# A change to a kernel

A Trainium2 kernel in raw Bass. Each change is traced through the code before it is run; then its result is given, and at the end why.

## The inputs

From the reference program:

~~~python
D_MODEL = 1024
BATCH = 1
SEQ = 512
DEPTH = 2
N_MIXERS = 2
HEAD_DIM = 64
N_HEADS = D_MODEL // HEAD_DIM
N_KV_HEADS = N_HEADS // 4
GROUP = N_HEADS // N_KV_HEADS
Q_DIM = N_HEADS * HEAD_DIM
KV_DIM = N_KV_HEADS * HEAD_DIM
QKV_DIM = Q_DIM + 2 * KV_DIM
WINDOW = 128
BLOCK = 128
ROT_DIM = HEAD_DIM // 4
ROPE_THETA = 500000.0
CONV_CH = D_MODEL
CONV_WIDTH = 31
D_FF = 2816
FFN_RES_WEIGHT = 0.5
NORM_EPS = 1e-6
LN_EPS = 1e-5
N_ATTN_LAYERS = (DEPTH + 1) // 2
N_CONV_LAYERS = DEPTH // 2
kernel_name = "hybrid_swa_sink_conformer_conv_macaron"
_drawn_inputs = setup_inputs
def setup_inputs(seed: int = 0) -> dict:
    key = jax.random.key(seed)
    ks = jax.random.split(key, 20)
    def nrm(k, shape, scale):
        return jax.random.normal(k, shape, jnp.float32) * scale
    na, nc = N_ATTN_LAYERS, N_CONV_LAYERS
    return {
        "x": nrm(ks[0], (BATCH, SEQ, D_MODEL), 1.0),
        "norm_pre": 1.0 + nrm(ks[1], (DEPTH, 3, D_MODEL), 0.05),
        "norm_post": 1.0 + nrm(ks[2], (DEPTH, 3, D_MODEL), 0.05),
        "w_ffn_in": nrm(ks[3], (DEPTH, 2, D_MODEL, 2 * D_FF), D_MODEL ** -0.5),
        "w_ffn_out": nrm(ks[4], (DEPTH, 2, D_FF, D_MODEL), D_FF ** -0.5),
        "attn_w_qkv": nrm(ks[5], (na, D_MODEL, QKV_DIM), D_MODEL ** -0.5),
        "attn_b_qkv": nrm(ks[6], (na, QKV_DIM), 0.02),
        "attn_w_o": nrm(ks[7], (na, Q_DIM, D_MODEL), Q_DIM ** -0.5),
        "attn_b_o": nrm(ks[8], (na, D_MODEL), 0.02),
        "attn_sinks": nrm(ks[9], (na, N_HEADS), 0.5),
        "conv_w_pw1": nrm(ks[10], (nc, D_MODEL, 2 * CONV_CH), D_MODEL ** -0.5),
        "conv_b_pw1": nrm(ks[11], (nc, 2 * CONV_CH), 0.02),
        "conv_w_dw": nrm(ks[12], (nc, CONV_WIDTH, CONV_CH), CONV_WIDTH ** -0.5),
        "conv_b_dw": nrm(ks[13], (nc, CONV_CH), 0.02),
        "conv_ln_g": 1.0 + nrm(ks[14], (nc, CONV_CH), 0.05),
        "conv_ln_b": nrm(ks[15], (nc, CONV_CH), 0.02),
        "conv_w_pw2": nrm(ks[16], (nc, CONV_CH, D_MODEL), CONV_CH ** -0.5),
        "conv_b_pw2": nrm(ks[17], (nc, D_MODEL), 0.02),
    }
def setup_inputs(seed=0):
    import zlib
    import numpy as np
    out = dict(_drawn_inputs(seed))
    spreads = {}
    factors = {'attn_sinks': 3.917, 'conv_b_pw1': 4.851, 'conv_ln_b': 5.182, 'conv_b_pw2': 3.273}
    for name, (base, spread) in spreads.items():
        noise = np.random.default_rng([zlib.crc32(name.encode()), seed]).standard_normal(out[name].shape)
        drawn = base * np.exp(spread * noise) if base else spread * noise
        out[name] = __import__('jax').numpy.asarray(drawn.astype(out[name].dtype))
    for name, factor in factors.items():
        out[name] = (out[name] * factor).astype(out[name].dtype)
    return out
~~~

## The kernel

This version passes the check below. Parts that the changes do not touch are left out, as marked.

~~~python
from contextlib import ExitStack
import numpy as np
import concourse.bass as bass
from concourse import mybir
F32 = mybir.dt.float32
F32R = mybir.dt.float32r
BF16 = mybir.dt.bfloat16
ALU = mybir.AluOpType
ACT = mybir.ActivationFunctionType
AX = mybir.AxisListType
P = 128
D = 1024
T = 512
KD = D // P
FF = 2816
KF = FF // P
FFN_GROUPS = (8, 8, 6)
HEADS, KV, HD = 16, 4, 64
GROUP = HEADS // KV
ROT, THETA = HD // 4, 500000.0
NB = T // P
CW = 31
RING = 4
BLK = 8
SLOT = BLK * P
EPS, LN_EPS = 1e-6, 1e-5
PH = 4
NT = T // PH
GC = P // PH
GROUPS = P // GC
SHIFTS = (CW - 2 + PH) // PH + 1
PAD = SHIFTS - 1
TAPS = SHIFTS * PH
EARLY = 4
SUBS = 6
HALF_WEIGHT = (0, 2, 3, 5)
FFN_SLOTS = 2 * KF + KD * len(FFN_GROUPS)
QKV_SLOTS, DOWN_SLOTS, PW1_SLOTS = 12, KD, 2 * KD
FFN0 = 0
QKV = FFN0 + FFN_SLOTS
WO = QKV + QKV_SLOTS
# ... lines 42 to 46 left out
SLOTS = FFN3 + FFN_SLOTS
# ... lines 48 to 53 left out
N_COLS = _at
def head_of(cp, b, cc):
    c = 2 * cp + cc
    return (2 * (c // GROUP) + b) * GROUP + c % GROUP
def build_program(nc, stream, xT, cols_in, rope_c, rope_s, perm_in, ident_in, ident_b_in, mask_in, taps_in, conv_in,
                  u_dram, z_dram, outT):
    ctx = ExitStack()
    with ctx:
        def sb(name, shape, dt=F32):
            return ctx.enter_context(nc.sbuf_tensor(name, shape, dt))
        def sem(name):
            return ctx.enter_context(nc.semaphore(name))
        h = sb("h_resid", [P, KD, T])
        x_hi, x_lo = sb("x_hi", [P, KD, T], F32R), sb("x_lo", [P, KD, T], F32R)
        a_hi, a_lo = sb("a_hi", [P, BLK, T], F32R), sb("a_lo", [P, BLK, T], F32R)
        f = sb("f_out", [P, KD, T])
        raw = sb("w_raw", [P, RING, SLOT])
        w_hi, w_lo = sb("w_hi", [P, RING, SLOT], F32R), sb("w_lo", [P, RING, SLOT], F32R)
        G, U = sb("gate_tmp", [P, 2, T]), sb("up_tmp", [P, 2, T])
        ss = sb("sum_sq", [P, T])
        sq = sb("sq_tmp", [P, 2, T])
        r_pre = sb("r_pre", [P, T])
        cols = sb("cols", [P, N_COLS])
        rc, rs = sb("rope_cos", [P, T]), sb("rope_sin", [P, T])
        perm, ident = sb("rope_perm", [P, P]), sb("ident", [P, P])
        ident_b, mask = sb("ident_b", [P, P], BF16), sb("mask", [P, 2, 2 * P], BF16)
        ones = sb("ones", [P, P])
        eps, tiny = sb("eps", [P, 2]), sb("tiny", [P, 2])
        qT = sb("qT", [P, KD, T])
        kT = sb("kT", [P, 2, T])
        V = sb("V", [P, NB, KV * HD])
        r_col, root_col = sb("r_col", [P, NB]), sb("root_col", [P, NB])
        mx, m_row, neg_m = sb("mx", [P, 2, 4]), sb("m_row", [P, 4]), sb("neg_m", [P, 2, 4])
        sink_in, sink_e = sb("sink_in", [P, 2, 4]), sb("sink_e", [P, 2, 4])
        row_sum, den = sb("row_sum", [P, 2, 4]), sb("den", [P, 4])
        fv = f[:, :, :].rearrange("p a n -> p (a n)")
        prob = [fv[:, i * 1024:(i + 1) * 1024].rearrange("p (j k) -> p j k", j=4) for i in range(2)]
        probT = [fv[:, 2048 + i * 1024:2048 + (i + 1) * 1024].rearrange("p (kb c) -> p kb c", kb=2)
                 for i in range(2)]
        Vf = V[:, :, :].rearrange("p a n -> p (a n)")
        u = [Vf[:, i * T:(i + 1) * T] for i in range(2)]
        ug = sb("u_groups", [P, 2, GROUPS, PAD + NT])
        taps = sb("taps", [P, 2, GROUPS, SHIFTS, PH])
        conv_c = sb("conv_consts", [P, GC + P + KD * GROUPS])
        same_c, same_q, b_dw = conv_c[:, 0:GC], conv_c[:, GC:GC + P], conv_c[:, GC + P:]
        extra = sb("tap_matrix", [P, SHIFTS * P])
        flat = (fv[:, i * SHIFTS * P:(i + 1) * SHIFTS * P] for i in range(KD * T // (SHIFTS * P)))
        mats = [m.rearrange("p (m c q) -> p m c q", m=SHIFTS, c=GC) for m in (*flat, extra[:, :])]
        kf = kT[:, :, :].rearrange("p a n -> p (a n)")
        zg = [z.rearrange("p (g n) -> p g n", g=GROUPS) for z in (kf[:, 0:T], kf[:, T:2 * T], rc[:, :], rs[:, :])]
        zsq = [z.rearrange("p (g n) -> p g n", g=GROUPS) for z in (G[:, 0, :], U[:, 0, :], ss[:, :])]
        m0, dl, var = sb("mean_early", [P, NT]), sb("mean_rest", [P, NT]), sb("var", [P, NT])
        dl_sq, std = m0, var
        early = sq[:, 0, :].rearrange("p (j n) -> p j n", j=EARLY)
        dl_diag, std_diag = G[:, 1, :], U[:, 1, :]
        y = qT
        diag = sq[:, 0, :].rearrange("p (t c) -> p t c", t=NB)
        bank = [ctx.enter_context(nc.psum_tensor(f"bank{i}", [P, T], F32)) for i in range(8)]
        STAT, BCAST = bank[4], bank[5]
        OUT_BANKS = 0, 1, 2, 3
        PE_OUT = len(OUT_BANKS)
        gains = [G[:, :, :].rearrange("p a n -> p (a n)")[:, k * P:(k + 1) * P] for k in range(PE_OUT)]
        def keys(n):
            return 2 * P if n else P
        def scored(out, n):
            return out[:, 0:2 * keys(n)].rearrange("p (c k) -> p c k", c=2)
        def v_out(t):
            return bank[2 + t // 2][:, t % 2 * 2 * P:(t % 2 + 1) * 2 * P]
        s_raw = [sem(f"raw_loaded{i}") for i in range(RING)]
        s_h0 = [sem(f"x_loaded{k}") for k in range(KD)]
# ... lines 124 to 131 left out
        s_half = sem("post_gain_halved")
        s_xhi, s_x = sem("x_hi_ready"), sem("x_ready")
        s_hsq, s_hacc = sem("h_squared"), sem("h_sq_added")
        s_fsq, s_facc = sem("f_squared"), sem("f_sq_added")
        s_h = sem("h_updated")
        s_stat, s_root, s_diag = sem("sum_sq_done"), sem("root_done"), sem("rms_inverted")
        s_bc, s_rpre = sem("rms_broadcast"), sem("r_pre_ready")
        s_act, s_prod, s_ahi, s_a = sem("gate_activated"), sem("gate_times_up"), sem("a_hi_ready"), sem("a_ready")
        s_dve = sem("vector_chain")
        s_qb, s_perm, s_rope = sem("qk_biased"), sem("qk_permuted"), sem("qk_rotated")
        s_v = sem("v_ready")
        s_qk, s_m, s_exp, s_p = sem("scores_ready"), sem("max_ready"), sem("exp_done"), sem("probs_ready")
        s_t, s_ta, s_tb = sem("probs_transposed"), sem("probT_prev"), sem("probT_own")
        s_pv, s_ohi, s_o = sem("pv_done"), sem("o_hi_ready"), sem("o_ready")
        s_sig, s_u = sem("gate_sigmoid"), sem("u_ready")
        s_taps = [sem(f"taps_loaded{i}") for i in range(2)]
        s_ud = [sem(f"u_in_dram{i}") for i in range(2)]
        s_ug = [sem(f"u_groups_loaded{i}") for i in range(2)]
        s_zd = [sem(f"z_in_dram{i}") for i in range(4)]
        s_y = [sem(f"y_loaded{j}") for j in range(KD)]
        s_mat, s_cv, s_zg = sem("tap_matrix_ready"), sem("group_convolved"), sem("z_groups_ready")
        s_early = sem("early_groups_added")
        s_m0mm, s_m0, s_zc = sem("early_mean_summed"), sem("early_mean_ready"), sem("z_centred")
        s_zsq, s_sqmm, s_dlmm = sem("z_squared"), sem("z_sq_summed"), sem("rest_summed")
        s_dl, s_dldiag, s_var = sem("rest_mean_ready"), sem("rest_mean_spread"), sem("var_ready")
# ... lines 157 to 162 left out
        HALVES = slice(0, T // 2), slice(T // 2, T)
        def col(name, i):
            return cols[:, COLS[name] + i:COLS[name] + i + 1]
        def blk(ring, s, k, width=P):
            return ring[:, s, k * width:(k + 1) * width]
        block = ctx.enter_context(nc.Block())
        @block.sync
        def _(sp):
            def first_slots(half, done):
                at = slice(half * SLOT // 2, (half + 1) * SLOT // 2)
                for s in range(RING):
                    sp.dma_start(raw[:, s, at], stream[s, :, at]).then_inc(done[s], 16)
            def x_chunks(k0, k1):
                for k in range(k0, k1):
                    sp.dma_start(h[:, k, :], xT[k * P:(k + 1) * P, :]).then_inc(s_h0[k], 16)
# ... lines 178 to 183 left out
            def load(n, s):
                sp.wait_ge(s_lo, n + (1 - RING))
                sp.dma_start(raw[:, s, :], stream[bass.ds(n, 1), :, :].rearrange("a p n -> p (a n)")
                             ).then_inc(s_raw[s], 16)
            def loads(turn0, turn1):
                with sp.Fori(turn0, turn1) as i:
                    for s in range(RING):
                        load(RING * i + s, s)
            def by_groups(dram, j):
                return dram[j, :, :].rearrange("(g c) (q n) -> (c q) g n", g=GROUPS, q=PH)
            def load_taps(j):
                if j >= 2:
                    sp.wait_ge(s_mat, GROUPS * (j - 1))
                sp.dma_start(taps[:, j % 2, :, :, :].rearrange("p g m q -> p (g m q)"), taps_in[j, :, :]
                             ).then_inc(s_taps[j % 2], 16)
            def store_u(j):
                sp.wait_ge(s_u, j + 1)
                sp.dma_start(u_dram[j, :, :], u[j % 2]).then_inc(s_ud[j % 2], 16)
            def load_groups(j):
                sp.wait_ge(s_ud[j % 2], 16 * (j // 2 + 1))
                if j >= 2:
                    sp.wait_ge(s_cv, GROUPS * (j - 1))
                sp.dma_start(ug[:, j % 2, :, PAD:], by_groups(u_dram, j)).then_inc(s_ug[j % 2], 16)
            def store_z(j):
                sp.wait_ge(s_zc, j + 1)
                sp.dma_start(by_groups(z_dram, j), zg[j % 4]).then_inc(s_zd[j % 4], 16)
            def load_y(j):
                sp.wait_ge(s_zd[j % 4], 16 * (j // 4 + 1))
                sp.dma_start(y[:, j, :], z_dram[j, :, :]).then_inc(s_y[j], 16)
# ... lines 213 to 250 left out
        def _(pool):
            pool.wait_ge(s_h0[KD - 1], 16)
            for dst, src in ((ident_b, ident_b_in), (ident, ident_in), (rc, rope_c), (rs, rope_s), (perm, perm_in)):
                pool.dma_start(dst[:, :], src[:, :]).then_inc(s_const, 16)
            pool.dma_start(mask[:, :, :], mask_in[:, :, :]).then_inc(s_const, 16)
            pool.dma_start(conv_c[:, :], conv_in[:, :]).then_inc(s_const, 16)
            for i in range(2):
                nc.gpsimd.memset(ug[:, i, :, 0:PAD], 0.0).then_inc(s_zeros, 1)
        CONSTS = 7 * 16
        @block.tensor
        def _(pe):
            def mm3(out, lw, lx, first, last):
                nc.tensor.matmul(out, lw[0], lx[0], start=first, stop=False)
                nc.tensor.matmul(out, lw[0], lx[1], start=False, stop=False)
                return nc.tensor.matmul(out, lw[1], lx[0], start=False, stop=last)
            def x_block(s, k, last=KD - 1):
                return mm3(bank[s][:, :], (blk(w_hi, s, k), blk(w_lo, s, k)), (x_hi[:, k, :], x_lo[:, k, :]),
                           k == 0, k == last)
            def keep_warm(count, out=7):
                for _ in range(count):
                    nc.tensor.matmul(bank[out][:, :], ident_b[:, :], mask[:, :, :], start=True, stop=True)
            def add_columns(src, first, last, blocks=range(NB)):
                for t in blocks:
                    ins = nc.tensor.matmul(STAT[:, t:t + 1], src[:, t * P:(t + 1) * P], ones[:, 0:1],
                                           start=(first and t == 0), stop=last, skip_group_check=True)
                return ins
            def broadcast():
                return nc.tensor.matmul(BCAST[:, :], ones[:, :], sq[:, 0, :],
                                        start=True, stop=True)
# ... lines 280 to 304 left out
                def columns():
                    if sub:
                        pe.wait_ge(s_root, 2 * sub)
                    pe.wait_ge(s_hacc, (KD - 2) * sub + KD - 2)
                    add_columns(f[:, 0, :], True, False)
                    pe.wait_ge(s_hsq, KD * sub + KD)
                    add_columns(f[:, KD - 1, :], False, True).then_inc(s_stat, 1)
                def spread():
                    pe.wait_ge(s_diag, 2 * sub + 1)
                    if sub:
                        pe.wait_ge(s_h, KD * sub)
                    broadcast().then_inc(s_bc, 1)
                four_slots(n0, KD, lambda k: (s_xhi, KD * sub + k + 1), lambda k: (s_x, KD * sub + k + 1),
                           columns, spread)
            def body(n, s):
                pe.wait_ge(s_lo, n + 1)
                pe.wait_ge(s_evac, n + (1 - RING))
                for k in range(KD):
                    last = x_block(s, k)
                last.then_inc(s_mm, 1)
            def bodies(n0, count):
                with pe.Fori(0, count // RING) as i:
                    for s in range(RING):
                        body(RING * i + (n0 + s), s)
            def down_slot(n, s, blocks=KD, ready=None):
                pe.wait_ge(s_lo, n + 1)
                pe.wait_ge(s_evac, n + (1 - RING))
                for k in range(blocks):
                    if ready:
                        pe.wait_ge(*ready(k))
                    last = mm3(bank[s][:, :], (blk(w_hi, s, k), blk(w_lo, s, k)),
                               (a_hi[:, k, :], a_lo[:, k, :]), k == 0, k == blocks - 1)
                last.then_inc(s_mm, 1)
            def last_slot(n, s, blocks=KD):
                pe.wait_ge(s_lo, n + 1)
                pe.wait_ge(s_evac, n + (1 - RING))
                for half, tok in enumerate(HALVES):
                    for k in range(blocks):
                        last = mm3(bank[(6, s)[half]][:, tok], (blk(w_hi, s, k), blk(w_lo, s, k)),
                                   (a_hi[:, k, tok], a_lo[:, k, tok]), k == 0, k == blocks - 1)
                    last.then_inc((s_mm0, s_mm)[half], 1)
            def down(n0, blocks, ready, final):
                turns = KD // RING
                with pe.Fori(0, turns - 1 if final else turns) as i:
                    for s in range(RING):
                        down_slot(RING * i + (n0 + s), s, blocks, ready if s == 0 else None)
                if final:
                    for s in range(RING - 1):
                        down_slot(n0 + KD - RING + s, s, blocks)
                    last_slot(n0 + KD - 1, RING - 1, blocks)
            def post_stat(sub):
# ... lines 356 to 362 left out
                pe.wait_ge(s_fsq, KD * (sub + 1))
                add_columns(sq[:, 1, :], False, True, range(NB // 2, NB)).then_inc(s_stat, 1)
                if sub == SUBS - 1:
                    pe.wait_ge(s_evac, SLOTS)
# ... lines 367 to 374 left out
            def add_residual(k0, k1):
                for k in range(k0, k1):
                    nc.tensor.matmul(bank[OUT_BANKS[k]][:, :], ident[:, :], h[:, k, :], start=True, stop=False)
            def output():
                add_residual(1, PE_OUT)
                pe.wait_ge(s_gain, 1)
                for k in range(PE_OUT):
                    pe.wait_ge(s_fn, k + 1)
                    nc.tensor.matmul(bank[OUT_BANKS[k]][:, :], gains[k], f[:, k, :], start=False, stop=True
                                     ).then_inc(s_sum, 1)
# ... lines 385 to 397 left out
            def qkv(n0, sub):
                first_body(n0, sub)
                pe.wait_ge(s_const, CONSTS)
                def permute(c):
                    pe.wait_ge(s_qb, c + 1)
                    if c >= 2:
                        pe.wait_ge(s_rope, c - 1)
                    src = kT[:, c, :] if c < 2 else qT[:, c - 2, :]
                    nc.tensor.matmul(bank[6 + c % 2][:, :], perm[:, :], src, start=True, stop=True
                                     ).then_inc(s_perm, 1)
# ... lines 408 to 412 left out
                for half in range(2):
                    n, s = n0 + 10 + half, 2 + half
                    pe.wait_ge(s_lo, n + 1)
                    for t in range(NB):
                        if half == 0 and t % 2 == 0:
                            pe.wait_ge(s_evac, n0 + 7 + t // 2)
# ... lines 419 to 442 left out
                    nc.tensor.matmul(scored(bank[(4, 0)[t % 2] + b], n), ident_b[:, :], mask[:, :, 2 * P - keys(n):],
                                     start=True, stop=False)
                for cc in range(2):
                    for b in range(2):
                        c, half = 2 * cp + cc, slice(b * HD, (b + 1) * HD)
                        last = nc.tensor.matmul(scored(bank[(4, 0)[t % 2] + b], n)[:, cc, :],
                                                qT[half, c, n * P:(n + 1) * P],
                                                kT[half, c // GROUP, (n + 1) * P - keys(n):(n + 1) * P],
                                                start=False, stop=(cc == 1))
                last.then_inc(s_qk, 1)
            def attention():
                def transposes(t):
                    if t > NB:
                        pe.wait_ge(s_ta, t - NB)
                    if t:
                        pe.wait_ge(s_tb, t)
                    if t == steps - 2:
                        keep_warm(4)
                    if 0 < t < NB:
                        keep_warm(2)
                    if t == 0:
                        pe.wait_ge(s_rope, 10)
                    pe.wait_ge(s_p, t + 1)
                    for kb in range(0 if t >= NB else 1, 2):
                        for j in range(4):
                            last = nc.tensor.transpose(bank[6 + kb][:, j * P:(j + 1) * P],
                                                       prob[t % 2][:, j, kb * P:(kb + 1) * P], ident[:, :])
                    last.then_inc(s_t, 1)
                def values(t):
                    n, cp = divmod(t, 4)
                    kc = cp // 2
                    if n:
                        pe.wait_ge(s_ta, t + 1 - NB)
                    pe.wait_ge(s_tb, t + 1)
                    if t == 0:
                        pe.wait_ge(s_v, 2)
                        pe.wait_ge(s_evac, QKV + QKV_SLOTS)
                    if t >= 2:
                        pe.wait_ge(s_o, t - 1)
                    for b in range(2):
                        for kb in range(0 if n else 1, 2):
                            kv = 2 * kc + b
                            last = nc.tensor.matmul(bank[2 + t % 2][b * HD:(b + 1) * HD, 0:2 * P],
                                                    V[:, n - 1 + kb, kv * HD:(kv + 1) * HD],
                                                    probT[t % 2][:, kb, b * 2 * P:(b + 1) * 2 * P],
                                                    start=(kb == (0 if n else 1)), stop=(kb == 1))
                    last.then_inc(s_pv, 1)
                def out_product(k0, k1):
                    for k in range(k0, k1):
# ... lines 492 to 495 left out
                        for s in range(2):
# ... lines 497 to 500 left out
                            if k == KD - 1:
                                last.then_inc(s_mm, 1)
                steps = 4 * NB
                for t in range(steps):
                    if t + 2 < steps:
# ... lines 506 to 532 left out
                def sum_groups(out, src, first, last):
                    for g in range(GROUPS):
                        ins = nc.tensor.matmul(out[:, 0:NT], same_q, src[:, g, :], start=(first and g == 0),
                                               stop=(last and g == GROUPS - 1))
                    return ins
                def sum_early():
                    pe.wait_ge(s_rpre, sub + 1)
                    for j in range(EARLY):
                        pe.wait_ge(s_early, j + 1)
                        last = nc.tensor.matmul(BCAST[:, 0:NT], same_q, early[:, j, :], start=(j == 0),
                                                stop=(j == EARLY - 1))
                    last.then_inc(s_m0mm, 1)
                def sum_rest(j):
                    pe.wait_ge(s_zc, j + 1)
                    sum_groups(BCAST, zg[j % 4], j == EARLY, j == KD - 1).then_inc(s_dlmm, 1)
                def sum_squares(j):
                    if j == 0:
                        pe.wait_ge(s_root, 2 * sub + 1)
                    pe.wait_ge(s_zsq, j + 1)
                    sum_groups(STAT, zsq[j % 3], j == 0, j == KD - 1).then_inc(s_sqmm, 1)
# ... lines 553 to 576 left out
            def layer_norm():
                pe.wait_ge(s_dldiag, 1)
                nc.tensor.matmul(bank[6][:, :], ones[:, :], dl_diag, start=True, stop=True).then_inc(s_lbc, 1)
                keep_warm(8, out=5)
                pe.wait_ge(s_ldiag, 1)
                nc.tensor.matmul(bank[7][:, :], ones[:, :], std_diag, start=True, stop=True).then_inc(s_lbc, 1)
                keep_warm(11, out=5)
                four_slots(PW2, -KD, lambda k: (s_zhi, k + 1), lambda k: (s_zlo, k + 1),
                           lambda: None, lambda: None)
                for s in range(RING - 1):
                    down_slot(PW2 + RING + s, s)
                last_slot(PW2 + KD - 1, RING - 1)
# ... lines 589 to 601 left out
        def _(act):
            def next_slot(n, s, turn):
                act.wait_ge(s_raw[s], 16 * turn + 32)
                act.wait_ge(s_mm, n + 1)
                nc.scalar.activation(w_hi[:, s, :], raw[:, s, :], ACT.Copy).then_inc(s_hi, 1)
            def x_chunk(sub, k):
                nc.scalar.activation(x_hi[:, k, :], h[:, k, :], ACT.Copy, scale=col("pre", sub * KD + k)
                                     ).then_inc(s_xhi, 1)
                nc.scalar.activation(f[:, k, :], h[:, k, :], ACT.Square).then_inc(s_hsq, 1)
            def root_of(stat_count):
                act.wait_ge(s_stat, stat_count)
                if stat_count > 1:
                    act.wait_ge(s_diag, stat_count - 1)
                nc.scalar.activation(root_col[:, :], STAT[:, 0:NB], ACT.Sqrt, bias=eps[:, 0:1], scale=1.0 / D
                                     ).then_inc(s_root, 1)
            def keep_r_pre(sub):
                act.wait_ge(s_bc, 2 * sub + 1)
                nc.scalar.activation(r_pre[:, :], BCAST[:, :], ACT.Copy).then_inc(s_rpre, 1)
            def sqrt_table():
                nc.scalar.activation(tiny[:, 0:1], eps[:, 0:1], ACT.Sqrt)
            def pair_steps(n, s, turn, q, chunk, first=False):
                if not first:
                    next_slot(n, s, turn)
                act.wait_ge(s_evac, n + 1)
                g = G[:, (s // 2) % 2, :]
                nc.scalar.activation(g, g, ACT.Silu).then_inc(s_act, 1)
                act.wait_ge(s_prod, q + 1)
                nc.scalar.activation(a_hi[:, chunk, :], U[:, (s // 2) % 2, :], ACT.Copy).then_inc(s_ahi, 1)
                next_slot(n + 1, s + 1, turn)
            def down(n0, last_of=None):
# ... lines 632 to 656 left out
            def boundary(sub, n0):
                root_of(2 * sub + 2)
                if sub == SUBS - 1:
                    for k in range(PE_OUT):
                        ins = nc.scalar.activation(gains[k], ident[:, :], ACT.Copy, scale=col("post", sub * KD + k))
                    ins.then_inc(s_gain, 1)
                    for k in range(PE_OUT):
                        act.wait_ge(s_sum, k + 1)
                        nc.scalar.activation(h[:, k, :], bank[OUT_BANKS[k]][:, :], ACT.Copy).then_inc(s_final, 1)
                    return
                next_slot(n0 - 1, RING - 1, n0 // RING - 1)
# ... lines 668 to 673 left out
            def ffn(n0, index, sub):
                n, q = n0, KF * index
                for g, chunks in enumerate(FFN_GROUPS):
                    if g == 0:
                        for p in range(2):
                            pair_steps(n + 2 * p, 2 * p, n // RING, q + p, p, first=(p == 0))
                    with act.Fori(1 if g == 0 else 0, 2 * chunks // RING) as i:
                        for p in range(2):
                            pair_steps(RING * i + (n + 2 * p), 2 * p, i + n // RING, 2 * i + (q + p),
                                       bass.ds(2 * i + p, 1))
                    n += 2 * chunks
                    down(n, sub if g == len(FFN_GROUPS) - 1 else None)
                    n += KD
                    q += chunks
                boundary(sub, n0 + FFN_SLOTS)
            def qkv(n0):
                for c in range(QKV_SLOTS):
# ... lines 691 to 693 left out
                    if 1 <= c <= 10:
                        act.wait_ge(s_evac, n)
                        dst = kT[:, c - 1, :] if c <= 2 else qT[:, c - 3, :]
                        nc.scalar.activation(dst, G[:, (c - 1) % 2, :], ACT.Identity, bias=col("b_qk", c - 1)
                                             ).then_inc(s_qb, 1)
# ... lines 699 to 703 left out
            def exps(t):
                act.wait_ge(s_m, t + 1)
                if t >= 2:
                    act.wait_ge(s_t, t - 1)
                for b in range(2):
                    for cc in range(2):
                        j = 2 * b + cc
                        nc.scalar.activation(prob[t % 2][:, j, 2 * P - keys(t // 4):],
                                             scored(bank[(4, 0)[t % 2] + b], t // 4)[:, cc, :], ACT.Exp,
                                             bias=neg_m[:, t % 2, j:j + 1], scale=HD ** -0.5,
                                             accum_out=row_sum[:, t % 2, j:j + 1])
                nc.scalar.activation(sink_e[:, t % 2, :], sink_in[:, t % 2, :], ACT.Exp).then_inc(s_exp, 1)
            def attention():
                def copy_prev(t):
                    act.wait_ge(s_t, t + 1)
                    if t >= 2:
                        act.wait_ge(s_pv, t - 1)
                    nc.scalar.activation(probT[t % 2][:, 0, :], bank[6][:, :], ACT.Copy).then_inc(s_ta, 1)
                def out_hi(t):
                    n, cp = divmod(t, 4)
                    act.wait_ge(s_pv, t + 1)
                    nc.scalar.activation(a_hi[:, 2 * cp:2 * cp + 2, n * P:(n + 1) * P],
                                         bank[2 + t % 2][:, 0:2 * P].rearrange("p (c q) -> p c q", c=2), ACT.Copy
                                         ).then_inc(s_ohi, 1)
                steps = 4 * NB
                for t in range(steps):
                    if 1 < t + 1 < steps:
                        exps(t + 1)
                    if t:
                        out_hi(t - 1)
                    if t >= NB:
                        copy_prev(t)
                out_hi(steps - 1)
            def conv(n0):
                def square(j):
                    act.wait_ge(s_zc, j + 1)
                    if j >= 3:
                        act.wait_ge(s_sqmm, j - 2)
                    nc.scalar.activation(zsq[j % 3], zg[j % 4], ACT.Square).then_inc(s_zsq, 1)
                for j in range(KD):
                    for e in range(2):
                        n = n0 + 2 * j + e
                        if n > n0:
                            next_slot(n, n % RING, n // RING)
                        if (j, e) == (KD - 1, 0):
                            act.wait_ge(s_u, KD - 1)
                            for i in range(3):
                                square(i)
                    act.wait_ge(s_evac, n + 1)
                    g = G[:, j % 2, :]
                    nc.scalar.activation(g, g, ACT.Sigmoid, bias=col("b_pw1", KD + j)).then_inc(s_sig, 1)
                sqrt_table()
                for j in range(3, KD):
                    square(j)
                act.wait_ge(s_var, 1)
                nc.scalar.activation(std[:, :], var[:, :], ACT.Sqrt, bias=eps[:, 1:2]).then_inc(s_lroot, 1)
                nc.scalar.activation(tiny[:, 1:2], eps[:, 0:1], ACT.Silu)
                for m in range(KD):
                    act.wait_ge(s_z, m + 1)
                    nc.scalar.activation(f[:, m, :].rearrange("p (n q) -> p q n", q=PH),
                                         y[:, m, :].rearrange("p (q n) -> p q n", q=PH), ACT.Silu,
                                         bias=col("ln_b", m), scale=col("ln_g", m)).then_inc(s_zact, 1)
                    act.wait_ge(s_zact, m + 1)
                    nc.scalar.activation(a_hi[:, m, :], f[:, m, :], ACT.Copy).then_inc(s_zhi, 1)
            act.wait_ge(s_ones, 1)
            sqrt_table()
            act.wait_ge(s_half, 1)
            for k in range(KD):
                act.wait_ge(s_h0[k], 16)
                x_chunk(0, k)
                if k in (0, 2):
                    at = slice(k // 2 * SLOT // 2, (k // 2 + 1) * SLOT // 2)
                    for s in range(RING):
                        act.wait_ge((s_raw0, s_raw)[k // 2][s], 16)
                        nc.scalar.activation(w_hi[:, s, at], raw[:, s, at], ACT.Copy
                                             ).then_inc((s_hi0, s_hi)[k // 2], 1)
            root_of(1)
# ... lines 781 to 794 left out
        def _(dve):
            chain = [0]
            def link(ins):
                chain[0] += 1
                ins.then_inc(s_dve, 1)
                dve.wait_ge(s_dve, chain[0])
            def next_slot(n, s):
                dve.wait_ge(s_hi, n + RING + 1)
                nc.vector.tensor_tensor(w_lo[:, s, :], raw[:, s, :], w_hi[:, s, :].bitcast(F32), ALU.subtract
                                        ).then_inc(s_lo, 1)
            def on_diagonals(done):
                link(nc.vector.reciprocal(r_col[:, :], root_col[:, :]))
                nc.vector.tensor_tensor(diag, ident[:, None, :].broadcast_to([P, NB, P]),
                                        r_col[:, :, None].broadcast_to([P, NB, P]), ALU.mult).then_inc(done, 1)
            def invert(count):
                dve.wait_ge(s_root, count)
                if count > 1:
                    dve.wait_ge(s_bc, count - 1)
                on_diagonals(s_diag)
            def x_lo_of(sub, k):
                dve.wait_ge(s_xhi, KD * sub + k + 1)
                nc.vector.scalar_tensor_tensor(out=x_lo[:, k, :], in0=h[:, k, :], scalar=col("pre", sub * KD + k),
                                               in1=x_hi[:, k, :].bitcast(F32), op0=ALU.mult, op1=ALU.subtract
                                               ).then_inc(s_x, 1)
            def add_h_square(sub, k):
                dve.wait_ge(s_hsq, KD * sub + k + 1)
                if k > 1:
                    dve.wait_ge(s_hacc, (KD - 2) * sub + k - 1)
                nc.vector.tensor_tensor(f[:, 0, :], f[:, 0, :], f[:, k, :], ALU.add).then_inc(s_hacc, 1)
            def scale_to(dst, s, n, rpre=None):
                dve.wait_ge(s_mm, n + 1)
                if rpre:
                    dve.wait_ge(s_rpre, rpre)
                nc.vector.tensor_tensor(dst, bank[s][:, :], r_pre[:, :], ALU.mult).then_inc(s_evac, 1)
# ... lines 829 to 841 left out
            def to_f(b, m, how, tok=slice(0, T)):
                if how == "set":
                    return nc.vector.tensor_copy(f[:, m, tok], bank[b][:, tok])
                if how == "add":
                    return nc.vector.tensor_tensor(f[:, m, tok], bank[b][:, tok], f[:, m, tok], ALU.add)
                return nc.vector.tensor_scalar(f[:, m, tok], bank[b][:, tok], col(how, m), None, ALU.add)
            def evacuate(n, s, m, how):
                dve.wait_ge(s_mm, n + 1)
                to_f(s, m, how).then_inc(s_evac, 1)
            def add_f_square(sub, m):
                dve.wait_ge(s_fsq, KD * sub + m + 1)
                if m > 1:
                    dve.wait_ge(s_facc, (KD - 2) * sub + m - 1)
                nc.vector.tensor_tensor(ss[:, :], ss[:, :], sq[:, m % 2, :], ALU.add).then_inc(s_facc, 1)
            def down(n0, how, last_of=None):
                if last_of is None:
# ... lines 858 to 878 left out
            def boundary(sub, n0):
# ... lines 880 to 883 left out
                def normalise(k):
                    nc.vector.tensor_tensor(f[:, k, :], f[:, k, :], BCAST[:, :], ALU.mult).then_inc(s_dve, 1)
                    chain[0] += 1
                def add_residual(k):
                    dve.wait_ge(s_dve, chain[0])
                    nc.vector.scalar_tensor_tensor(out=h[:, k, :], in0=f[:, k, :], scalar=col("post", sub * KD + k),
                                                   in1=h[:, k, :], op0=ALU.mult, op1=ALU.add).then_inc(s_h, 1)
                if sub == SUBS - 1:
                    for k in range(PE_OUT):
# ... lines 893 to 909 left out
            def ffn(n0, index, sub):
                n, q = n0, KF * index
                for g, chunks in enumerate(FFN_GROUPS):
                    if g == 0:
                        for p in range(2):
                            pair_steps(n + 2 * p, 2 * p, q + p, p, sub + 1, first=(p == 0))
                    with dve.Fori(1 if g == 0 else 0, 2 * chunks // RING) as i:
                        for p in range(2):
                            pair_steps(RING * i + (n + 2 * p), 2 * p, 2 * i + (q + p), bass.ds(2 * i + p, 1),
                                       sub + 1)
                    n += 2 * chunks
                    down(n, "add" if g else "set", sub if g == len(FFN_GROUPS) - 1 else None)
                    n += KD
                    q += chunks
                boundary(sub, n0 + FFN_SLOTS)
            def qkv(n0):
                dve.wait_ge(s_const, CONSTS)
                def rotate(c):
                    x = kT[:, c, :] if c < 2 else qT[:, c - 2, :]
                    dve.wait_ge(s_perm, c + 1)
                    nc.vector.tensor_tensor(U[:, 0, :], bank[6 + c % 2][:, :], rs[:, :], ALU.mult)
                    link(nc.vector.tensor_tensor(U[:, 1, :], x, rc[:, :], ALU.mult))
                    nc.vector.tensor_tensor(x, U[:, 0, :], U[:, 1, :], ALU.add).then_inc(s_rope, 1)
                    dve.wait_ge(s_rope, c + 1)
                after = {4: (0, 1), 5: (2, 3), 6: (4, 5), 7: (6,), 8: (7,), 9: (8,), 10: (9,)}
# ... lines 935 to 948 left out
                dve.wait_ge(s_mm, n0 + QKV_SLOTS)
                for t in range(NB):
                    nc.vector.scalar_tensor_tensor(out=V[:, t, :], in0=v_out(t),
                                                   scalar=r_col[:, t:t + 1],
                                                   in1=cols[:, COLS["b_v"]:COLS["b_v"] + 2 * P],
                                                   op0=ALU.mult, op1=ALU.add).then_inc(s_evac if t % 2 else s_v, 1)
            def maxima(t):
                n, cp = divmod(t, 4)
                i = t % 2
                sinks = cols[:, COLS["sinks"] + 4 * cp:COLS["sinks"] + 4 * cp + 4]
                dve.wait_ge(s_qk, t + 1)
                if t >= 2:
                    dve.wait_ge(s_exp, t - 1)
                for b in range(2):
                    ins = nc.vector.reduce_max(mx[:, i, 2 * b:2 * b + 2],
                                               scored(bank[(4, 0)[i] + b], n),
                                               axis=AX.X)
                link(ins)
                link(nc.vector.scalar_tensor_tensor(out=m_row[:, :], in0=mx[:, i, :], scalar=HD ** -0.5,
                                                    in1=sinks, op0=ALU.mult, op1=ALU.max))
                nc.vector.tensor_scalar(neg_m[:, i, :], m_row[:, :], -1.0, None, ALU.mult)
                nc.vector.tensor_tensor(sink_in[:, i, :], sinks, m_row[:, :], ALU.subtract).then_inc(s_m, 1)
            def normalise(t):
                i = t % 2
                dve.wait_ge(s_exp, t + 1)
                link(nc.vector.tensor_tensor(den[:, :], row_sum[:, i, :], sink_e[:, i, :], ALU.add))
                link(nc.vector.reciprocal(den[:, :], den[:, :]))
                for j in range(4):
                    at = slice(2 * P - keys(t // 4), 2 * P)
                    ins = nc.vector.tensor_scalar(prob[i][:, j, at], prob[i][:, j, at], den[:, j:j + 1], None,
                                                  ALU.mult)
                ins.then_inc(s_p, 1)
            def attention():
                def copy_own(t):
                    dve.wait_ge(s_t, t + 1)
                    if t >= 2:
                        dve.wait_ge(s_pv, t - 1)
                    nc.vector.tensor_copy(probT[t % 2][:, 1, :], bank[7][:, :]).then_inc(s_tb, 1)
                def out_lo(t):
                    n, cp = divmod(t, 4)
                    at = slice(2 * cp, 2 * cp + 2), slice(n * P, (n + 1) * P)
                    dve.wait_ge(s_ohi, t + 1)
                    nc.vector.tensor_tensor(a_lo[:, at[0], at[1]],
                                            bank[2 + t % 2][:, 0:2 * P].rearrange("p (c q) -> p c q", c=2),
                                            a_hi[:, at[0], at[1]].bitcast(F32), ALU.subtract).then_inc(s_o, 1)
                steps = 4 * NB
                for t in range(steps):
                    if t:
                        normalise(t)
                    if t + 2 < steps:
                        maxima(t + 2)
                    if t:
                        out_lo(t - 1)
                    copy_own(t)
                out_lo(steps - 1)
                next_slot(WO - 1, (WO - 1) % RING)
            def conv(n0):
                def gate(j):
                    if j >= 2:
                        dve.wait_ge(s_ud[j % 2], 16 * (j // 2))
                    dve.wait_ge(s_sig, j + 1)
                    nc.vector.scalar_tensor_tensor(out=u[j % 2].rearrange("p (q n) -> p n q", q=PH),
                                                   in0=U[:, j % 2, :].rearrange("p (n q) -> p n q", q=PH),
                                                   scalar=col("b_pw1", j),
                                                   in1=G[:, j % 2, :].rearrange("p (n q) -> p n q", q=PH),
                                                   op0=ALU.add, op1=ALU.mult).then_inc(s_u, 1)
                def matrices(j):
                    shape = [P, SHIFTS, GC, PH]
                    dve.wait_ge(s_taps[j % 2], 16 * (j // 2 + 1))
                    for g in range(GROUPS):
                        if j:
                            dve.wait_ge(s_cv, GROUPS * (j - 1) + g + 1)
                        nc.vector.tensor_tensor(mats[g], same_c[:, None, :, None].broadcast_to(shape),
                                                taps[:, j % 2, g, :, None, :].broadcast_to(shape), ALU.mult
                                                ).then_inc(s_mat, 1)
                def biased(j):
                    dve.wait_ge(s_cv, GROUPS * (j + 1))
                    if j >= 4:
                        dve.wait_ge(s_zd[j % 4], 16)
                        dve.wait_ge(s_zsq, j - 3)
                    if j - 4 >= EARLY:
                        dve.wait_ge(s_dlmm, j - 4 - EARLY + 1)
                    nc.vector.tensor_tensor(zg[j % 4], bank[6 + j % 2][:, :].rearrange("p (g n) -> p g n", g=GROUPS),
                                            b_dw[:, GROUPS * j:GROUPS * (j + 1), None].broadcast_to([P, GROUPS, NT]),
                                            ALU.add).then_inc(s_zg, 1)
                def centre(j):
                    dve.wait_ge(s_zg, j + 1)
                    nc.vector.tensor_tensor(zg[j % 4], zg[j % 4], m0[:, None, :].broadcast_to([P, GROUPS, NT]),
                                            ALU.subtract).then_inc(s_zc, 1)
                def on_phases(out, v, done):
                    nc.vector.tensor_tensor(out.rearrange("p (q n) -> p q n", q=PH),
                                            ident[:, 0:PH, None].broadcast_to([P, PH, NT]),
                                            v[:, None, :].broadcast_to([P, PH, NT]), ALU.mult).then_inc(done, 1)
# ... lines 1042 to 1096 left out
            def z_lo_of(m):
                dve.wait_ge(s_zhi, m + 1)
                nc.vector.tensor_tensor(a_lo[:, m, :], f[:, m, :], a_hi[:, m, :].bitcast(F32), ALU.subtract
                                        ).then_inc(s_zlo, 1)
# ... lines 1101 to 1104 left out
            for sub in HALF_WEIGHT:
                at = cols[:, COLS["post"] + sub * KD:COLS["post"] + (sub + 1) * KD]
                ins = nc.vector.tensor_scalar(at, at, 0.5, None, ALU.mult)
            ins.then_inc(s_half, 1)
            dve.wait_ge(s_half, 1)
            for k in range(KD):
# ... lines 1111 to 1133 left out
def up_slots(w):
    n = w.shape[1] // P
    return w.reshape(KD, P, n, P).transpose(2, 1, 0, 3).reshape(n, P, SLOT)
def down_slots(w):
    k = w.shape[0] // P
    out = np.zeros((KD, P, BLK, P), w.dtype)
    out[:, :, :k] = w.reshape(k, P, KD, P).transpose(2, 1, 0, 3)
    return out.reshape(KD, P, SLOT)
def ffn_slots(w_in, w_out):
    pairs = np.stack([up_slots(w_in[:, :FF]), up_slots(w_in[:, FF:])], 1)
    parts, c = [], 0
    for chunks in FFN_GROUPS:
        parts.append(pairs[c:c + chunks].reshape(2 * chunks, P, SLOT))
        parts.append(down_slots(w_out[c * P:(c + chunks) * P]))
        c += chunks
    return parts
# ... lines 1150 to 1165 left out
    return rc, rs, perm, np.eye(P, dtype=np.float32), mask
def tap_places(w):
    out = np.zeros((KD, GC, PH, GROUPS, SHIFTS, PH), w.dtype)
    w = w.reshape(CW, KD, GROUPS, GC)
    for m in range(SHIFTS):
        for p in range(PH):
            for q in range(PH):
                tap = CW - 1 + PH * (m - PAD) + p - q
                if 0 <= tap < CW:
                    out[:, :, p, :, m, q] = w[tap].transpose(0, 2, 1)
    return out.reshape(KD, P, GROUPS * TAPS)
def group_tables():
    i = np.arange(P)
    same_c = (i[:, None] // PH == np.arange(GC)[None, :]).astype(np.float32)
    same_q = (i[:, None] % PH == i[None, :] % PH).astype(np.float32)
    return same_c, same_q
def kernel(x, norm_pre, norm_post, w_ffn_in, w_ffn_out, attn_w_qkv, attn_b_qkv, attn_w_o, attn_b_o, attn_sinks,
# ... lines 1183 to 1200 left out
    def cols(v):
        return v.reshape(-1, P).T
# ... lines 1203 to 1211 left out
    ins = {"stream": stream, "xT": np.ascontiguousarray(x[0].T), "cols_in": np.ascontiguousarray(col_in),
           "rope_c": rc, "rope_s": rs, "perm_in": perm, "ident_in": ident, "ident_b_in": ident.astype(bf),
           "mask_in": mask.astype(bf), "taps_in": tap_places(w_dw.reshape(CW, D)),
           "conv_in": np.concatenate([same_c, same_q, b_groups], 1)}
    nc = bacc.Bacc("TRN2", target_bir_lowering=False, num_devices=1)
    args = [nc.dram_tensor(n, a.shape, mybir.dt.from_np(a.dtype), kind="ExternalInput").ap() for n, a in ins.items()]
    out = nc.dram_tensor("outT", (D, T), F32, kind="ExternalOutput").ap()
    scratch = [nc.dram_tensor(n, (KD, P, T), F32).ap() for n in ("u_scratch", "z_scratch")]
# ... lines 1220 to 1223 left out
~~~

## The check

Each version is built for the chip and then run in the instruction-level simulator with its race detector on. The run must end, and the outputs must be finite and agree with the reference within bounds. A version can fail by a data race, a semaphore race, a deadlock, NaN or inf, wrong values, a read of memory that it has not written, or a refusal by the build. The simulator fills memory that was never written with NaN and refuses most reads of bytes that still belong to an earlier tile.

## Change 1, to the kernel above

~~~diff
--- before.py
+++ after.py
@@ -85,7 +85,7 @@
         r_col, root_col = sb("r_col", [P, NB]), sb("root_col", [P, NB])
         mx, m_row, neg_m = sb("mx", [P, 2, 4]), sb("m_row", [P, 4]), sb("neg_m", [P, 2, 4])
         sink_in, sink_e = sb("sink_in", [P, 2, 4]), sb("sink_e", [P, 2, 4])
-        row_sum, den = sb("row_sum", [P, 2, 4]), sb("den", [P, 4])
+        row_sum, den = sb("row_sum", [P, 2, 4]), sb("den", [P, 2, 4])
         fv = f[:, :, :].rearrange("p a n -> p (a n)")
         prob = [fv[:, i * 1024:(i + 1) * 1024].rearrange("p (j k) -> p j k", j=4) for i in range(2)]
         probT = [fv[:, 2048 + i * 1024:2048 + (i + 1) * 1024].rearrange("p (kb c) -> p kb c", kb=2)
@@ -108,7 +108,9 @@
         dl_diag, std_diag = G[:, 1, :], U[:, 1, :]
         y = qT
         diag = sq[:, 0, :].rearrange("p (t c) -> p t c", t=NB)
-        bank = [ctx.enter_context(nc.psum_tensor(f"bank{i}", [P, T], F32)) for i in range(8)]
+        bank = [ctx.enter_context(nc.psum_tensor(f"bank{i}", [P, T], F32)) for i in range(6)]
+        pair = ctx.enter_context(nc.psum_tensor("bank67", [P, 2, T], F32))
+        bank += [pair[:, 0, :], pair[:, 1, :]]
         STAT, BCAST = bank[4], bank[5]
         OUT_BANKS = 0, 1, 2, 3
         PE_OUT = len(OUT_BANKS)
@@ -141,7 +143,7 @@
         s_qb, s_perm, s_rope = sem("qk_biased"), sem("qk_permuted"), sem("qk_rotated")
         s_v = sem("v_ready")
         s_qk, s_m, s_exp, s_p = sem("scores_ready"), sem("max_ready"), sem("exp_done"), sem("probs_ready")
-        s_t, s_ta, s_tb = sem("probs_transposed"), sem("probT_prev"), sem("probT_own")
+        s_t, s_tb = sem("probs_transposed"), sem("probT_copied")
         s_pv, s_ohi, s_o = sem("pv_done"), sem("o_hi_ready"), sem("o_ready")
         s_sig, s_u = sem("gate_sigmoid"), sem("u_ready")
         s_taps = [sem(f"taps_loaded{i}") for i in range(2)]
@@ -452,8 +454,6 @@
                 last.then_inc(s_qk, 1)
             def attention():
                 def transposes(t):
-                    if t > NB:
-                        pe.wait_ge(s_ta, t - NB)
                     if t:
                         pe.wait_ge(s_tb, t)
                     if t == steps - 2:
@@ -471,8 +471,6 @@
                 def values(t):
                     n, cp = divmod(t, 4)
                     kc = cp // 2
-                    if n:
-                        pe.wait_ge(s_ta, t + 1 - NB)
                     pe.wait_ge(s_tb, t + 1)
                     if t == 0:
                         pe.wait_ge(s_v, 2)
@@ -714,11 +712,12 @@
                                              accum_out=row_sum[:, t % 2, j:j + 1])
                 nc.scalar.activation(sink_e[:, t % 2, :], sink_in[:, t % 2, :], ACT.Exp).then_inc(s_exp, 1)
             def attention():
-                def copy_prev(t):
+                def copy_blocks(t):
+                    kb0 = 0 if t >= NB else 1
                     act.wait_ge(s_t, t + 1)
                     if t >= 2:
                         act.wait_ge(s_pv, t - 1)
-                    nc.scalar.activation(probT[t % 2][:, 0, :], bank[6][:, :], ACT.Copy).then_inc(s_ta, 1)
+                    nc.scalar.activation(probT[t % 2][:, kb0:, :], pair[:, kb0:, :], ACT.Copy).then_inc(s_tb, 1)
                 def out_hi(t):
                     n, cp = divmod(t, 4)
                     act.wait_ge(s_pv, t + 1)
@@ -731,8 +730,7 @@
                         exps(t + 1)
                     if t:
                         out_hi(t - 1)
-                    if t >= NB:
-                        copy_prev(t)
+                    copy_blocks(t)
                 out_hi(steps - 1)
             def conv(n0):
                 def square(j):
@@ -971,19 +969,14 @@
             def normalise(t):
                 i = t % 2
                 dve.wait_ge(s_exp, t + 1)
-                link(nc.vector.tensor_tensor(den[:, :], row_sum[:, i, :], sink_e[:, i, :], ALU.add))
-                link(nc.vector.reciprocal(den[:, :], den[:, :]))
+                link(nc.vector.tensor_tensor(den[:, i, :], row_sum[:, i, :], sink_e[:, i, :], ALU.add))
+                link(nc.vector.reciprocal(den[:, i, :], den[:, i, :]))
                 for j in range(4):
                     at = slice(2 * P - keys(t // 4), 2 * P)
-                    ins = nc.vector.tensor_scalar(prob[i][:, j, at], prob[i][:, j, at], den[:, j:j + 1], None,
+                    ins = nc.vector.tensor_scalar(prob[i][:, j, at], prob[i][:, j, at], den[:, i, j:j + 1], None,
                                                   ALU.mult)
                 ins.then_inc(s_p, 1)
             def attention():
-                def copy_own(t):
-                    dve.wait_ge(s_t, t + 1)
-                    if t >= 2:
-                        dve.wait_ge(s_pv, t - 1)
-                    nc.vector.tensor_copy(probT[t % 2][:, 1, :], bank[7][:, :]).then_inc(s_tb, 1)
                 def out_lo(t):
                     n, cp = divmod(t, 4)
                     at = slice(2 * cp, 2 * cp + 2), slice(n * P, (n + 1) * P)
@@ -999,7 +992,6 @@
                         maxima(t + 2)
                     if t:
                         out_lo(t - 1)
-                    copy_own(t)
                 out_lo(steps - 1)
                 next_slot(WO - 1, (WO - 1) % RING)
             def conv(n0):
~~~

### Trace

1. The diff, hunk by hunk.
- `den` grows from `[P, 4]` to `[P, 2, 4]`.
- Banks 6 and 7 become `pair[:, 0, :]` and `pair[:, 1, :]` of one PSUM tensor `[P, 2, T]`.
- `s_ta` is removed; `s_tb` stays under a new name.
- PE `transposes` loses `wait_ge(s_ta, t - NB)`.
- PE `values` loses `wait_ge(s_ta, t + 1 - NB)`.
- ACT `copy_prev` becomes `copy_blocks`: it reads `pair[:, kb0:, :]`, writes `probT[t % 2][:, kb0:, :]`, increments `s_tb`.
- The ACT loop calls `copy_blocks(t)` for every t.
- DVE `normalise` indexes `den[:, i, ...]`.
- DVE `copy_own` and its call go, with the waits `s_t >= t + 1` and `s_pv >= t - 1`.

2. PSUM space and operands. Six tensors of 512 × 4 B = 2048 B plus `pair` at 4096 B give 16384 B, exactly the 16 KiB per partition and the same total as eight banks before. `pair` follows 12288 B, so each half is one 2 KiB bank and every matmul into `bank[6]` or `bank[7]` stays inside a bank. `copy_blocks` for t >= 4 reads 1024 fp32 over two banks on ScalarE. The Trainium skill (Advanced Engine Details and Errata) says trn2 can read several PSUM banks in one instruction. Shapes match: `probT[i]` is `[P, 2, 512]`, as is `pair`. `bank[6 + j % 2][:, :]` now slices an access pattern, which keeps the shape `[P, 512]`.

3. Counts of `s_tb`. `copy_blocks` increments once for each t = 0..15, 16 in all. `transposes(t)` needs t, `values(t)` needs t + 1, at most 16. One engine increments, in order. For t = 0..3, `kb0 = 1`: only bank 7 is read, which `transposes` writes with `kb` in `range(1, 2)`, and `values` with n = 0 reads only `kb = 1`. For t = 4, both halves are written, copied and read. `transposes(5)` waits `s_tb >= 5`, so `copy_blocks(4)` has finished reading both banks; this replaces the `s_ta` wait. `copy_blocks(t)` overwrites `probT[t % 2]` after `s_pv >= t - 1`, that is after `values(t - 2)`.

4. Can the new ACT order block? ACT trip t issues `exps(t + 1)`, `out_hi(t - 1)`, `copy_blocks(t)`. For t >= 4 this is the place `copy_prev(t)` held, and `values(t)` already waited on it. For t = 1..3: `exps(t + 1)` needs `s_m >= t + 2` from `maxima(t + 1)`, issued on DVE trip t - 1, and `s_t >= t`; `out_hi(t - 1)` needs `values(t - 1)`, which needs `copy_blocks(t - 1)` from the previous trip. The PE loop order is left out. The printed waits form no cycle.

5. What did `copy_own` order on the DVE queue? DVE trip t was `normalise(t)`, `maxima(t + 2)`, `out_lo(t - 1)`, `copy_own(t)`. Its wait `s_t >= t + 1` held DVE until `transposes(t)` finished, and `transposes(t)` runs only after `s_p >= t + 1`. So every later DVE instruction came after the completion of `normalise(t)`'s last `tensor_scalar`. With the wait gone, each buffer DVE writes later needs another path.

6. `den`: `normalise(t)` writes `den[:, i, :]`, last read as a pointer scalar by `normalise(t - 2)`. It waits `s_exp >= t + 1`; `exps(t)` waits `s_t >= t - 1`, so `transposes(t - 2)` is done, which followed `s_p >= t - 1`. With t = 2: `s_exp >= 3`, `s_t >= 1`, `s_p >= 1`, which is `normalise(0)`. The split by parity makes this chain sufficient; `normalise(t + 1)` touches the other half. The write comes before the read under `link` twice.

7. `prob[i]`: `normalise(t)` rewrites it in place after `exps(t)`, and `exps(t + 2)` overwrites it after `s_t >= t + 1`. Neither relied on `copy_own`.

8. `mx` and `m_row`: `maxima(t + 2)` writes `mx[:, i, :]` after the linked read in `maxima(t)`. `m_row` is single. `maxima(u)` writes it in the linked `scalar_tensor_tensor`, then reads it in the `neg_m` and `sink_in` lines, the last incrementing `s_m`. Does `maxima(u + 1)` overwrite it before those reads complete? On trip t, `maxima(t + 2)` waits `s_exp >= t + 1`, and `normalise(t)` waits the same. `exps(t)` waits `s_m >= t + 1`, which covers `maxima(t)` only, not `maxima(t + 1)`.

9. Other paths to `maxima(t + 1)`. Between its reads and the next write lie, on DVE, `out_lo(t - 2)`, the links of `normalise(t)` and `link(ins)` in `maxima(t + 2)`. Each link waits for a later DVE instruction to complete. The Trainium skill (PSUM — Partial Sum Buffer) states that the VectorE queue is strict FIFO. `copy_own(t - 1)` waited on `s_t >= t`, which reaches back to `normalise(t - 1)`, issued before `maxima(t + 1)`; it never covered these reads. At trip 0, `maxima(2)` follows `maxima(1)` with `link(ins)` between. The removal takes nothing from this ordering, which rests on `link(ins)` before the write.

10. `neg_m`, `sink_in`, `row_sum`, `sink_e`. `maxima(t + 2)` writes slot i after `s_exp >= t + 1`, so `exps(t)` has read it. `exps(t + 2)` writes `row_sum[:, i]` and `sink_e[:, i]` after `s_t >= t + 1`, which follows `normalise(t)`.

11. Banks 6 and 7 across engines. `keep_warm` writes `bank[7]` at t = 1..3 and t = 14, placed after `wait_ge(s_tb, t)`, so `copy_blocks(t - 1)` has read the bank. `copy_blocks(t)` waits `s_t >= t + 1`, raised by the last transpose; matmuls complete in program order, so the warm-up writes precede it. At t = 0, `transposes` waits `s_rope >= 10`, after DVE's last read of `bank[6 + c % 2]`. After attention, `values(15)` waits `s_tb >= 16`, so any later PE write to either bank follows the last copy. Only ACT reads these banks in attention now. Elsewhere, `rotate` reads one half while `permute` writes the other; these are different banks and different bytes of `pair`.

12. `f` after attention. `probT` and `prob` alias `f`. ACT's last write is `copy_blocks(15)`; `values(15)` follows it, `out_hi(15)` waits `s_pv >= 16`, and DVE's `out_lo(15)` waits `s_ohi >= 16`. DVE's later writes to `f` come behind that wait. `out_lo(t)` keeps its own wait on `s_ohi`.

13. Left out are the PE attention loop, `scores`, the calls of `normalise(0)`, `maxima(0)`, `maxima(1)` and `exps(0..1)`, and the convolution; the diff shows no other use of `s_ta`.

14. Weighing. The counts meet, the shapes match, and each wait removed has a replacement chain. The riskiest new accesses are the write of `den[:, i, :]` without `copy_own`'s wait, closed by `act.wait_ge(s_t, t - 1)` in `exps` through `dve.wait_ge(s_exp, t + 1)`, and the two-bank read in `copy_blocks`, closed by `pe.wait_ge(s_tb, t)`. A smaller risk is the handling of `pair` as one tensor by the build or the detector. The forecast is a pass.

Verdict before the run: it passes the check (chance of passing: 80 in 100).

### Result

The version passed the check. It also gave the right result on a Trainium2 chip.

## Why change 1 passed

A near version failed with a data race:

~~~text
RaceCondition: Single-core race (core 0)
WRITE(den) without proper synchronization with prior op READ(den) which is DVE instruction #487, but this WRITE is only synchronized with DVE instructions through #486.
Prior Instruction I-9547 : DVE TensorScalarPtr wait:S[vector_chain]>=83 out=[dt.float32@f_out_set:[[4096, 128], [1, 256]]] in=[dt.float32@f_out_set:[[4096, 128], [1, 256]], dt.float32@den_set:[[4, 128], [1, 1]]] op0=AluOpType.mult reverse0=False op1=AluOpType.bypass reverse1=False apply_transpose=False is_tensor_scalar_addr=False is_scalar_tensor_tensor=False is_tensor_tensor_scan=False negate_second_output=False 
[cut]
~~~

From that version to this one:

~~~diff
--- before.py
+++ after.py
@@ -86,5 +86,5 @@
         mx, m_row, neg_m = sb("mx", [P, 2, 4]), sb("m_row", [P, 4]), sb("neg_m", [P, 2, 4])
         sink_in, sink_e = sb("sink_in", [P, 2, 4]), sb("sink_e", [P, 2, 4])
-        row_sum, den = sb("row_sum", [P, 2, 4]), sb("den", [P, 4])
+        row_sum, den = sb("row_sum", [P, 2, 4]), sb("den", [P, 2, 4])
         fv = f[:, :, :].rearrange("p a n -> p (a n)")
         prob = [fv[:, i * 1024:(i + 1) * 1024].rearrange("p (j k) -> p j k", j=4) for i in range(2)]
@@ -970,9 +970,9 @@
                 i = t % 2
                 dve.wait_ge(s_exp, t + 1)
-                link(nc.vector.tensor_tensor(den[:, :], row_sum[:, i, :], sink_e[:, i, :], ALU.add))
-                link(nc.vector.reciprocal(den[:, :], den[:, :]))
+                link(nc.vector.tensor_tensor(den[:, i, :], row_sum[:, i, :], sink_e[:, i, :], ALU.add))
+                link(nc.vector.reciprocal(den[:, i, :], den[:, i, :]))
                 for j in range(4):
                     at = slice(2 * P - keys(t // 4), 2 * P)
-                    ins = nc.vector.tensor_scalar(prob[i][:, j, at], prob[i][:, j, at], den[:, j:j + 1], None,
+                    ins = nc.vector.tensor_scalar(prob[i][:, j, at], prob[i][:, j, at], den[:, i, j:j + 1], None,
                                                   ALU.mult)
                 ins.then_inc(s_p, 1)
~~~

The weakest place is `den`. The removed `copy_own(t)` carried `dve.wait_ge(s_t, t + 1)`, which followed `s_p >= t + 1`. That wait put the reads of `den` in `normalise(t)` before the write in `normalise(t + 1)`. Without it, `normalise(t + 1)` waits on `s_exp >= t + 2`; `exps(t + 1)` waits `s_t >= t`, which reaches `normalise(t - 1)`, one trip short. Up to t = 13 the links of `maxima(t + 2)` still stand between the reads and the write; at t = 14 they do not.

The near version, with one `den`, failed there. The message says the write was synchronized through DVE #486 while the read is #487, `I-9547`, a `tensor_scalar` into `f_out` with `den` as scalar. Its width of 256 means t >= 4; the printed loop leaves t = 14, the one trip where `t + 2 < steps` is false and another `normalise` follows, so no link of `maxima` stands between the two calls.

The rule comes from the message: on DVE a write after a read, with no explicit drain between them, needs a semaphore path to that read. With `den[:, i, :]` the last reader is `normalise(t - 2)`, reached by `act.wait_ge(s_t, t - 1)` through `dve.wait_ge(s_exp, t + 1)`. The Trainium skill (VectorE: DVE Perf Modes) warns of read-after-write on one engine; whether this write-after-read harms a chip was not run.

The trace in hindsight. The forecast was right. Steps 5 and 6 decided it: step 5 found the ordering lost with `copy_own`, and step 6 closed it by the parity split; the chain `s_exp >= 3`, `s_t >= 1`, `s_p >= 1` recounts correctly. Steps 4, 11 and 13 rested on left-out lines, the PE attention loop and `scores`; step 2 took the place of `pair` after 12288 B from allocation order, which no printed line states. The pass and the chip run settle the doubts about `pair`, the two-bank read and `m_row`, whose write `link(ins)` covers.

To carry over. When an instruction moves off an engine, list the waits that leave with it and retrace, for each single buffer that engine rewrites every trip, the semaphore path from the last read to the next write, including the last trips where conditional calls drop out.
